# A change to a kernel

A Trainium2 kernel in Tile. Each change is traced through the code before it is run; then its result is given, and at the end why.

## The inputs

From the reference program:

~~~python
D_MODEL = 2048
BATCH = 1
SEQ = 256
DEPTH = 1
D_MIX = D_MODEL
DA_WIDTH = D_MIX // 2
DA_HEADS = 8
DA_HEAD_V = DA_WIDTH // DA_HEADS
DA_HEAD_QK = DA_HEAD_V // 2
GLA_WIDTH = D_MIX - DA_WIDTH
GLA_HEADS = 4
GLA_KEY_DIM = GLA_WIDTH // 2
GLA_HEAD_K = GLA_KEY_DIM // GLA_HEADS
GLA_HEAD_V = GLA_WIDTH // GLA_HEADS
GLA_GATE_RANK = 16
GLA_GATE_NORMALIZER = 16.0
GLA_CHUNK = 64
Q_BLOCK = 128
D_FF = ((8 * D_MODEL // 3 + 255) // 256) * 256
CONV_WIDTH = 3
NORM_EPS = 1e-6
N_MOD = 6
PROJ_SIZES = (DA_WIDTH, DA_WIDTH, DA_WIDTH,
              GLA_KEY_DIM, GLA_KEY_DIM, GLA_WIDTH,
              GLA_WIDTH, GLA_GATE_RANK)
N_PROJ = sum(PROJ_SIZES)
PROJ_SPLITS = tuple(int(s) for s in np.cumsum(PROJ_SIZES)[:-1])
kernel_name = "hybrid_diffattn_gla_convffn_adaln"
_drawn_inputs = setup_inputs
def setup_inputs(seed: int = 0) -> dict:
    key = jax.random.key(seed)
    ks = jax.random.split(key, 20)
    n = jax.random.normal
    f = jnp.float32
    return {
        "x": n(ks[0], (BATCH, SEQ, D_MODEL), f),
        "c": n(ks[1], (BATCH, D_MODEL), f),
        "w_ada": n(ks[2], (DEPTH, D_MODEL, N_MOD * D_MODEL), f) * D_MODEL ** -0.5,
        "b_ada": n(ks[3], (DEPTH, N_MOD * D_MODEL), f) * 0.02,
        "g_mix_norm": 1.0 + 0.02 * n(ks[4], (DEPTH, D_MODEL), f),
        "w_in": n(ks[5], (DEPTH, D_MODEL, N_PROJ), f) * D_MODEL ** -0.5,
        "diff_lambda": 0.1 * n(ks[6], (DEPTH, 4, DA_HEAD_QK), f),
        "g_diff_subln": 1.0 + 0.02 * n(ks[7], (DEPTH, DA_HEAD_V), f),
        "w_gk_up": n(ks[8], (DEPTH, GLA_GATE_RANK, GLA_KEY_DIM), f) * GLA_GATE_RANK ** -0.5,
        "b_gk": 0.02 * n(ks[9], (DEPTH, GLA_KEY_DIM), f),
        "g_gla_norm": 1.0 + 0.02 * n(ks[10], (DEPTH, GLA_HEAD_V), f),
        "w_o": n(ks[11], (DEPTH, D_MIX, D_MODEL), f) * D_MIX ** -0.5,
        "g_ffn_norm": 1.0 + 0.02 * n(ks[12], (DEPTH, D_MODEL), f),
        "w_up": n(ks[13], (DEPTH, D_MODEL, 2 * D_FF), f) * D_MODEL ** -0.5,
        "w_conv": n(ks[14], (DEPTH, CONV_WIDTH, D_FF), f) * CONV_WIDTH ** -0.5,
        "b_conv": 0.02 * n(ks[15], (DEPTH, D_FF), f),
        "w_down": n(ks[16], (DEPTH, D_FF, D_MODEL), f) * D_FF ** -0.5,
        "g_final": 1.0 + 0.02 * n(ks[17], (D_MODEL,), f),
    }
def setup_inputs(seed=0):
    import zlib
    import numpy as np
    out = dict(_drawn_inputs(seed))
    spreads = {}
    factors = {'g_mix_norm': 4.398,
     'g_diff_subln': 62.624,
     'b_gk': 23.42,
     'g_gla_norm': 31.189,
     'g_ffn_norm': 13.275,
     'b_conv': 21.309,
     'g_final': 23.784}
    for name, (base, spread) in spreads.items():
        noise = np.random.default_rng([zlib.crc32(name.encode()), seed]).standard_normal(out[name].shape)
        drawn = base * np.exp(spread * noise) if base else spread * noise
        out[name] = __import__('jax').numpy.asarray(drawn.astype(out[name].dtype))
    for name, factor in factors.items():
        out[name] = (out[name] * factor).astype(out[name].dtype)
    return out
~~~

## The kernel

This version passes the check below. Parts that the changes do not touch are left out, as marked.

~~~python
import math
from contextlib import ExitStack
import concourse.bass as bass
from concourse import mybir
from concourse._compat import with_exitstack
F32 = mybir.dt.float32
F32R = mybir.dt.float32r
BF16 = mybir.dt.bfloat16
U8 = mybir.dt.uint8
AF = mybir.ActivationFunctionType
ALU = mybir.AluOpType
AX = mybir.AxisListType
P = 128
T = 256
NTB = T // P
D = 2048
KT = D // P
KGROUPS = (2, 4, 4, 6)
DA_HEADS = 8
GLA_HEADS = 4
D_FF = 5632
NCH = D_FF // 512
FT = D_FF // P
EPS = 1e-6
DA_SCALE = 64 ** -0.5
GLA_SCALE = 128 ** -0.5
LAM_INIT = 0.8 - 0.6 * math.exp(-0.3 * 0)
NLEV = 7
R_K, R_LAST, R_LATER, R_WO, R_SP, R_UP = 1.2, 0.8, 0.5, 0.5, 1.0, 0.2
F_GLA, F_DA0, F_DA1 = 1.8, 1.5, 1.6
TAIL_O = 0
UGROUPS = (4, 4, 8)
NSP = 7
NK = 9
FIRST_PE = (1, 3, 15)
C_DQ, C_DK, C_DV, C_GQ, C_GK, C_GV, C_GG, C_LOW = 0, 1024, 2048, 3072, 3584, 4096, 5120, 6144
@with_exitstack
def tile_decoder_layer(
    ctx: ExitStack, tc, x, c, w_ada, b_ada, g_mix_norm, w_in, diff_lambda, g_diff_subln,
    w_gk_up, b_gk, g_gla_norm, w_o, g_ffn_norm, w_up, w_conv, b_conv, w_down, g_final, out,
):
    nc = tc.nc
    PSUM = bass.MemoryType.PSUM
    V, A, G, PE = nc.vector, nc.scalar, nc.gpsimd, nc.tensor
    const = ctx.enter_context(tc.tile_pool(name="const", bufs=1))
    xpool = ctx.enter_context(tc.tile_pool(name="xpool", bufs=1))
    accp = ctx.enter_context(tc.tile_pool(name="accp", bufs=2))
    stage = ctx.enter_context(tc.tile_pool(name="stage", bufs=1))
    ktp = ctx.enter_context(tc.tile_pool(name="ktp", bufs=8))
    RAW, WH, WL = 5, 3, 3
# ... lines 51 to 54 left out
    w_down_v = w_down[0].rearrange("(kt p) n -> p kt n", p=P)
    def kt_tile(name):
        return ktp.tile([P, 2, 2, T], F32R, tag="kt", name=name)
    bg, credit, rate = [], [0.0], [0.0]
    fg, fcredit, frate = [], [0.0], [0.0]
    def fstep():
        while fg:
            if next(fg[0], "end") != "end":
                return
            fg.pop(0)
    def fdrain():
        while fg:
            fstep()
    def step():
        while bg:
            if next(bg[0][1], "end") != "end":
                return
            bg.pop(0)
    def drain(name):
        while any(n == name for n, _ in bg):
            step()
    def load_unit(view, kt, c0):
        credit[0] += rate[0]
        while credit[0] >= 1.0:
            credit[0] -= 1.0
            step()
        fcredit[0] = fcredit[0] + frate[0] if fg else 0.0
        while fcredit[0] >= 1.0:
            fcredit[0] -= 1.0
            fstep()
        raw = stage.tile([P, 2, 512], F32, tag="raw", name="raw", bufs=RAW)
        nc.sync.dma_start(out=raw, in_=view[:, kt:kt + 2, c0:c0 + 512])
        h = stage.tile([P, 2, 512], F32R, tag="wh", name="wh", bufs=WH)
        l = stage.tile([P, 2, 512], F32R, tag="wl", name="wl", bufs=WL)
        A.activation(h, raw, AF.Copy)
        V.tensor_tensor(l, raw, h, op=ALU.subtract)
        return h, l
    def b_block(ps, view, c0, kts, xt, first, last, done=None, tail=0):
        units = kts[::2]
        groups = [[kt] for kt in units[:len(units) - tail]] + ([units[-tail:]] if tail else [])
        for gi, group in enumerate(groups):
            ws = [(kt, *load_unit(view, kt, c0)) for kt in group]
            seq = [(kt, h, l, j, m) for kt, h, l in ws for j in range(2) for m in range(4)]
            if len(group) > 1:
                seq.sort(key=lambda x: x[4] // 2)
            for kt, h, l, j, m in seq:
                k = kt + j
                ms = slice(m * P, (m + 1) * P)
                for i, (w, xx) in enumerate(((h, 0), (h, 1), (l, 0))):
                    PE.matmul(
                        ps[:, m * T:(m + 1) * T], w[:, j, ms], xt[k][:, xx, :],
                        start=(first and k == kts[0] and m % 2 == 0 and i == 0),
                        stop=(last and k == kts[-1] and m % 2 == 1 and i == 2),
                        skip_group_check=True,
                    )
                if done and k == kts[-1] and m % 2:
                    done(m - 1)
                    done(m)
    def a_block(ps, view, c0, kts, xt, first, last, tbs=(0, 1)):
        for kt in kts[::2]:
            h, l = load_unit(view, kt, c0)
            for j in range(2):
                k = kt + j
                for tb in tbs:
                    tsl = slice(tb * P, (tb + 1) * P)
                    for i, (w, xx) in enumerate(((h, 0), (l, 0), (h, 1))):
                        PE.matmul(
                            ps[:, tb * 512:(tb + 1) * 512], xt[k][:, xx, tsl], w[:, j, :],
                            start=(first and k == kts[0] and i == 0),
                            stop=(last and k == kts[-1] and i == 2),
                            skip_group_check=True,
                        )
    ident = const.tile([P, P], F32, name="ident")
    G.memset(ident, 0.0)
    G.affine_select(out=ident, in_=ident, compare_op=ALU.not_equal, fill=1.0, base=0,
                    pattern=[[-1, P]], channel_multiplier=1)
    ones = const.tile([P, P], F32, name="ones")
    V.memset(ones, 1.0)
    EPSN = {P: 0, T: 1, D: 2}
    epsn = const.tile([P, 3], F32, name="epsn")
    for n, i in EPSN.items():
        V.memset(epsn[:, i:i + 1], n * EPS)
    def exp_ln_tables():
        tc.keep_in_program_order(A.preload_act_table_set("natural_log_exp_and_others"))
    def rsqrt_m2(dst, src, n, t):
        A.activation(dst, src, AF.Ln, bias=epsn[:, EPSN[n]:EPSN[n] + 1])
        A.activation(dst, dst, AF.Exp, scale=-0.5)
        V.tensor_tensor(t, dst, dst, op=ALU.mult)
        V.scalar_tensor_tensor(t, src, n * EPS, t, op0=ALU.add, op1=ALU.mult)
        V.scalar_tensor_tensor(dst, t, -3.0, dst, op0=ALU.add, op1=ALU.mult)
    vecs = [c[0], g_mix_norm[0], g_ffn_norm[0]]
    cols = const.tile([P, 3 * KT], F32, name="cols")
    bcol = const.tile([P, 6 * KT], F32, name="bcol")
    nconv = const.tile([P, 4, FT], F32, name="nconv")
    xT = xpool.tile([P, KT, T], F32, name="xT")
    s2 = const.tile([P, KT], F32, name="s2")
    sh2 = const.tile([P, KT], F32, name="sh2")
    gt1 = const.tile([P, KT], F32, name="gt1")
    gt2 = const.tile([P, KT], F32, name="gt2")
    w_ada4 = w_ada_v.rearrange("p kt (s n) -> p kt s n", n=D)
    CK, GM, GF = 0, KT, 2 * KT
    def ada_gen(segs, width, c0, finish, psp, on_pe=()):
        n = width * len(segs)
        per = 1024 // n
        acc = accp.tile([P, n], F32, tag="acc", name="acc")
        ps, began = None, False
        n_end = sum(k in on_pe for k in (KT - 2, KT - 1)) // 2 * 2
        if on_pe:
            ps = psp().tile([P, 512], F32, tag="ms", name="ps_mod")
        def columns(src, col):
            for i in range(n // P):
                PE.matmul(ps[:, i:i + 1], src[:, i * P:(i + 1) * P], col, start=(not began and i == 0),
                          stop=False, skip_group_check=True)
        for kt in range(0, KT, per):
            raw = stage.tile([P, per, n], F32, tag="raw", name="raw_a", bufs=RAW)
# ... lines 170 to 185 left out
            if kt + per == KT - n_end or kt + per == KT and not n_end:
                if not on_pe:
                    ps = psp().tile([P, 512], F32, tag="ms", name="ps_mod")
# ... lines 189 to 192 left out
    def mod_cols(s_out, sh_out, seg, g_off, k0, n):
        def finish(ps):
            a, b = k0, k0 + n
            V.tensor_tensor(sh_out[:, a:b], ps[:, 0:n], bcol[:, seg * KT + a:seg * KT + b], op=ALU.add)
            V.tensor_tensor(s_out[:, a:b], ps[:, n:2 * n],
                            bcol[:, (seg + 1) * KT + a:(seg + 1) * KT + b], op=ALU.add)
            V.scalar_tensor_tensor(s_out[:, a:b], s_out[:, a:b], 1.0, cols[:, g_off + a:g_off + b],
                                   op0=ALU.add, op1=ALU.mult)
        return finish
    def gate_cols(dst, seg, hf):
        def finish(ps):
            V.tensor_tensor(dst[:, hf * 8:(hf + 1) * 8], ps[:, 0:8],
                            bcol[:, seg * KT + hf * 8:seg * KT + (hf + 1) * 8], op=ALU.add)
        return finish
    def norm_T(tmp, rst, s_col, sh_col, k0, name, gran):
        res = kt_tile(name)
        val = tmp.tile([P, 2, T], F32, tag="xv", name="xv", bufs=2)
        for j in range(0, 2, gran):
            js = slice(j, j + gran)
            V.tensor_tensor(val[:, js], xT[:, k0 + j:k0 + j + gran],
                            rst.unsqueeze(1).to_broadcast([P, gran, T]), op=ALU.mult)
            for i in range(j, j + gran):
                k = k0 + i
                A.activation(val[:, i], val[:, i], AF.Identity, scale=s_col[:, k:k + 1], bias=sh_col[:, k:k + 1])
            A.activation(res[:, 0, js], val[:, js], AF.Copy)
            V.tensor_tensor(res[:, 1, js], val[:, js], res[:, 0, js], op=ALU.subtract)
        return [res[:, :, i] for i in range(2)]
    p1 = ExitStack()
    c1 = p1.enter_context(tc.tile_pool(name="c1", bufs=1))
    prj = p1.enter_context(tc.tile_pool(name="prj", bufs=1))
    t1 = p1.enter_context(tc.tile_pool(name="t1", bufs=1))
    psm = p1.enter_context(tc.tile_pool(name="psm", bufs=2, space=PSUM))
    pss = p1.enter_context(tc.tile_pool(name="pss", bufs=4, space=PSUM))
    tc.keep_in_program_order(A.preload_act_table_set("silu_and_others"))
    colst = t1.tile([3 * KT, P], F32, tag="w4", name="colst", bufs=3)
    bst = t1.tile([6 * KT, P], F32, tag="w4", name="bst", bufs=3)
    for i, v in enumerate(vecs):
        (nc.sync, nc.scalar, nc.scalar)[i].dma_start(
            out=colst[i * KT:(i + 1) * KT], in_=v.rearrange("(r p) -> r p", p=P))
    nc.scalar.dma_start(out=bst, in_=b_ada[0].rearrange("(r p) -> r p", p=P))
    ps = pss.tile([P, 512], F32, tag="ms", name="ps_cols")
    PE.transpose(ps[:, 0:3 * KT], colst, ident[0:3 * KT, 0:3 * KT])
    V.tensor_copy(cols, ps[:, 0:3 * KT])
    A.activation(cols[:, CK:CK + KT], cols[:, CK:CK + KT], AF.Silu)
    exp_ln_tables()
    V.tensor_scalar(cols[:, GM:GM + 2 * KT], cols[:, GM:GM + 2 * KT], -0.5 * math.sqrt(D), None, op0=ALU.mult)
    ps = pss.tile([P, 512], F32, tag="ms", name="ps_bcol")
    PE.transpose(ps[:, 0:6 * KT], bst, ident[0:6 * KT, 0:6 * KT])
    A.activation(bcol, ps[:, 0:6 * KT], AF.Copy)
    xtok = [[ktp.tile([P, D // 2], F32, tag="kt", name=f"xtok{tb}{hf}") for hf in range(2)] for tb in range(NTB)]
    for tb in range(NTB):
        for hf in range(2):
            nc.scalar.dma_start(out=xtok[tb][hf], in_=x[0, tb * P:(tb + 1) * P, hf * 1024:(hf + 1) * 1024])
    s1 = c1.tile([P, KT], F32, name="s1")
    sh1 = c1.tile([P, KT], F32, name="sh1")
    causal = c1.tile([P, NTB, T], BF16, name="causal")
    wlowh = c1.tile([P, KT, 16], F32R, name="wlowh")
    wlowl = c1.tile([P, KT, 16], F32R, name="wlowl")
    gdiff = c1.tile([P, P], F32, name="gdiff")
    ggla = c1.tile([P, T], F32, name="ggla")
    lam2 = c1.tile([P, 2], F32, name="lam2")
    neglam = c1.tile([P, 1], F32, name="neglam")
    identh = c1.tile([P, DA_HEADS, P], BF16, name="identh")
    cmat = c1.tile([P, NLEV + 2, P], F32R, name="cmat")
    masks = c1.tile([P, NLEV, P], U8, name="masks")
    lowT = c1.tile([32, T], F32, name="lowT")
    def setup_consts():
        dlam = t1.tile([P, 6, 64], F32, tag="w4", name="dlam", bufs=3)
        dl2 = dlam[:, 4:6]
        wlow = t1.tile([P, KT, 16], F32, tag="w4", name="wlow", bufs=3)
        cz = t1.tile([P, NTB, T], F32, tag="w4", name="cz", bufs=3)
        nc.scalar.dma_start(out=wlow, in_=w_in_v[:, :, C_LOW:C_LOW + 16])
        nc.scalar.dma_start(out=gdiff, in_=g_diff_subln[0].partition_broadcast(P))
        nc.scalar.dma_start(out=ggla, in_=g_gla_norm[0].partition_broadcast(P))
        nc.scalar.dma_start(out=dlam[:, 0:4], in_=diff_lambda[0].partition_broadcast(P))
        A.activation(wlowh, wlow, AF.Copy)
        V.tensor_tensor(wlowl, wlow, wlowh, op=ALU.subtract)
        V.tensor_scalar(gdiff, gdiff, -0.5 * (1.0 - LAM_INIT) * math.sqrt(P), None, op0=ALU.mult)
        V.tensor_scalar(ggla, ggla, -0.5 * GLA_SCALE * math.sqrt(T), None, op0=ALU.mult)
        G.memset(lowT, 1.0)
        V.tensor_tensor(dl2, dlam[:, 0:4:2], dlam[:, 1:4:2], op=ALU.mult)
        V.tensor_reduce(lam2, dl2, axis=AX.X, op=ALU.add)
        A.activation(lam2, lam2, AF.Exp)
        V.tensor_tensor(neglam, lam2[:, 1:2], lam2[:, 0:1], op=ALU.subtract)
        V.tensor_scalar(neglam, neglam, -LAM_INIT, None, op0=ALU.add)
        for tb in range(NTB):
            G.iota(cz[:, tb], pattern=[[1, T]], base=-tb * P, channel_multiplier=-1,
                   allow_small_or_imprecise_dtypes=True)
            G.affine_select(out=cz[:, tb], in_=cz[:, tb], compare_op=ALU.is_ge, fill=-1e30,
                            base=tb * P, pattern=[[-1, T]], channel_multiplier=1)
        V.tensor_copy(causal, cz)
        for h in range(DA_HEADS):
            V.tensor_scalar(identh[:, h], ident, 2.0 ** -(h + 1) / DA_SCALE, None, op0=ALU.mult)
        for l in range(NLEV + 2):
            cf = t1.tile([P, P], F32, tag="w4", name="cf", bufs=3)
            G.memset(cf, 1.0)
            if l < NLEV:
                h = 1 << l
                nb = P // (2 * h)
                v = cf.rearrange("p (n two h) -> p n two h", two=2, h=h)
                f, s = v[:, :, 0, :], v[:, :, 1, :]
# ... lines 294 to 308 left out
        for l in range(NLEV):
            h = 1 << l
            nb = P // (2 * h)
            mf = t1.tile([P, P], F32, tag="w4", name="mf", bufs=3)
# ... lines 313 to 315 left out
            G.affine_select(out=s, in_=s, compare_op=ALU.is_ge, fill=0.0, base=0,
                            pattern=[[-2 * h, nb], [0, h]], channel_multiplier=1)
            G.affine_select(out=s, in_=s, compare_op=ALU.is_ge, fill=0.0, base=h - 1,
                            pattern=[[2 * h, nb], [0, h]], channel_multiplier=-1)
            V.tensor_copy(masks[:, l], mf)
    BLOCKS = [
        ("gk", C_GK, True), ("gq", C_GQ, True), ("gv0", C_GV, False), ("gv1", C_GV + 512, False),
        ("gg0", C_GG, False), ("gg1", C_GG + 512, False),
        ("dq0", C_DQ, True), ("dk0", C_DK, True), ("dv0", C_DV, False),
        ("dq1", C_DQ + 512, True), ("dk1", C_DK + 512, True), ("dv1", C_DV + 512, False),
    ]
    BLOCKS, LATER = BLOCKS[:NK], BLOCKS[NK:]
    pj = {n: prj.tile([P, 1024], F32, name=f"pj_{n}") for n, _, _ in BLOCKS}
    def silu_gates():
        for hp in range(2):
            A.activation(pj[f"gg{hp}"], pj[f"gg{hp}"], AF.Silu)
        exp_ln_tables()
        for hp in range(2):
            gv = pj[f"gg{hp}"].rearrange("p (a b) -> p a b", b=T)
            V.tensor_tensor(gv, gv, ggla.unsqueeze(1).to_broadcast([P, 4, T]), op=ALU.mult)
    lsh = c1.tile([P, NTB, 512], F32R, name="lsh")
    lsl = c1.tile([P, NTB, 512], F32R, name="lsl")
    def log_decay():
        wgk = t1.tile([32, 512], F32, tag="w4", name="wgk", bufs=3)
        G.memset(wgk, 0.0)
        nc.scalar.dma_start(out=wgk[0:16], in_=w_gk_up[0])
        nc.scalar.dma_start(out=wgk[16:17], in_=b_gk[0:1, :])
        for tb in range(NTB):
            ps = pss.tile([P, 512], F32, tag="ms", name="ps_z")
            PE.matmul(ps, lowT[:, tb * P:(tb + 1) * P], wgk, start=True, stop=True)
            e = t1.tile([P, 512], F32, tag="w4", name="lse", bufs=3)
            m = t1.tile([P, 512], F32, tag="w4", name="lsm", bufs=3)
            A.activation(e, ps, AF.Abs)
            V.tensor_scalar(m, ps, 0.0, None, op0=ALU.min)
            A.activation(e, e, AF.Exp, scale=-1.0)
            A.activation(e, e, AF.Ln, bias=1.0)
            V.tensor_tensor(m, m, e, op=ALU.subtract)
            A.activation(lsh[:, tb], m, AF.Copy)
            V.tensor_tensor(lsl[:, tb], m, lsh[:, tb], op=ALU.subtract)
    def finish_T(ps, dst, xi):
        n = ps.shape[1] // T
        pv = ps.rearrange("p (n t) -> p n t", t=T)
        A.activation(dst[:, 0, xi:xi + n], pv, AF.Copy)
        V.tensor_tensor(dst[:, 1, xi:xi + n], pv, dst[:, 0, xi:xi + n], op=ALU.subtract)
    Ws, gates_ready = {}, []
    def gla_a(hd):
        hp, hh = hd // 2, hd % 2
        if hd % 2 == 0:
            W = [t1.tile([P, 4, NTB, P], F32, tag=f"W{i}", name=f"W{i}") for i in range(2)]
        else:
            W = [prj.tile([P, 4, NTB, P], F32, tag=f"pj_{n}", name=f"W_{n}") for n in ("dk1", "dv1")]
        hsl = slice(hd * P, (hd + 1) * P)
        for tb in range(NTB):
            for half in range(2):
                ps = pss.tile([P, 512], F32, tag="ms", name="ps_e")
# ... lines 371 to 390 left out
        for tb, src in ((0, kv), (1, qv)):
# ... lines 392 to 394 left out
    def gla_b(hd):
        W = Ws[hd]
# ... lines 397 to 399 left out
        at = t1.tile([P, 3, P], F32, tag="at", name="at", bufs=2)
        a01 = at[:, 0:2]
        for e in range(0, NLEV + 1, 2):
            ps = pss.tile([P, 512], F32, tag="ms", name="ps_a")
# ... lines 404 to 417 left out
        pc = pss.tile([P, 512], F32, tag="ms", name="ps_c")
# ... lines 419 to 421 left out
        po = pss.tile([P, 512], F32, tag="ms", name="ps_o")
# ... lines 423 to 427 left out
        ss, rr, rt = (t1.tile([P, NTB], F32, tag=f"ogs{i}", name=f"ogs{i}", bufs=2) for i in range(3))
        sq = t1.tile([P, T], F32, tag="ogq", name="ogq", bufs=2)
        for tb in range(NTB):
# ... lines 431 to 436 left out
        for tb in range(NTB):
# ... lines 438 to 440 left out
    def gla_T(hd):
        hp, hh = hd // 2, hd % 2
        mixT[4 + hd] = kt_tile(f"mixT{4 + hd}")
        pt = pss.tile([P, 512], F32, tag="ms", name="ps_t")
        for i in range(2):
            for tb in range(NTB):
                c0 = tb * 512 + hh * T + i * P
                PE.transpose(pt[:, i * T + tb * P:i * T + (tb + 1) * P], pj[f"gg{hp}"][:, c0:c0 + P], ident)
        finish_T(pt, mixT[4 + hd], 0)
    da_st = {}
    def da_a(h):
        b, hb = h // 4, h % 4
        q, k = pj[f"dq{b}"], pj[f"dk{b}"]
        st = t1.tile([P, NTB, 8], F32, tag="st", name="st", bufs=3)
        pt = prj.tile([P, NTB, 2, T], F32, tag=("pj_gv0", "pj_gv1")[h % 2], name="pt")
        ps = [pss.tile([P, 512], F32, tag="ms", name=f"ps_s{m}") for m in range(2)]
# ... lines 457 to 475 left out
    def da_b(h):
# ... lines 477 to 479 left out
        pd_ps = pss.tile([P, 512], F32, tag="ms", name="ps_pd")
        V.reciprocal(st[:, :, 4:6], st[:, :, 2:4])
        V.scalar_tensor_tensor(st[:, :, 6:7], st[:, :, 5:6], neglam[:, 0:1], st[:, :, 2:3],
                               op0=ALU.mult, op1=ALU.mult)
        for tb in range(NTB):
            n = (tb + 1) * P
            V.scalar_tensor_tensor(ptile[:, tb, 0, 0:n], ptile[:, tb, 1, 0:n], st[:, tb, 6:7],
                                   ptile[:, tb, 0, 0:n], op0=ALU.mult, op1=ALU.add)
        for i, (tb, kb) in enumerate(((0, 0), (1, 0), (1, 1))):
            PE.transpose(pd_ps[:, i * P:(i + 1) * P], ptile[:, tb, 0, kb * P:(kb + 1) * P], ident)
        pdT = t1.tile([P, 3, P], F32, tag="at", name="pdT", bufs=2)
        A.activation(pdT, pd_ps[:, 0:384].rearrange("p (a b) -> p a b", b=P), AF.Copy)
        yield
        po = pss.tile([P, 512], F32, tag="ms", name="ps_od")
        v0, v1 = (v[:, tb * 512 + hb * P:tb * 512 + (hb + 1) * P] for tb in range(2))
        PE.matmul(po[:, 0:P], pdT[:, 0], v0, start=True, stop=True, skip_group_check=True)
        PE.matmul(po[:, P:2 * P], pdT[:, 1], v0, start=False, stop=False, skip_group_check=True)
        PE.matmul(po[:, P:2 * P], pdT[:, 2], v1, start=False, stop=True, skip_group_check=True)
        yield
        o = pj[f"dq{b}"][:, hb * T:(hb + 1) * T].rearrange("p (t n) -> p t n", t=NTB)
        sq = t1.tile([P, P], F32, tag="odq", name="odq", bufs=1)
        ss, rr, rt = (t1.tile([P, NTB], F32, tag=f"ods{i}", name=f"ods{i}", bufs=2) for i in range(3))
        for tb in range(NTB):
            A.activation(sq, po[:, tb * P:(tb + 1) * P], AF.Square, scale=st[:, tb, 4:5],
                         accum_out=ss[:, tb:tb + 1])
        rsqrt_m2(rr, ss, P, rt)
        V.tensor_tensor(rr, rr, st[:, :, 4], op=ALU.mult)
        for tb in range(NTB):
            V.scalar_tensor_tensor(o[:, tb], po[:, tb * P:(tb + 1) * P], rr[:, tb:tb + 1], gdiff,
                                   op0=ALU.mult, op1=ALU.mult)
        yield
    def da_T(hp):
        b, hb = hp // 2, hp % 2 * 2
        mixT[hp] = kt_tile(f"mixT{hp}")
        pt = pss.tile([P, 512], F32, tag="ms", name="ps_ot")
        for i in range(2):
            for tb in range(NTB):
                c0 = (hb + i) * T + tb * P
                PE.transpose(pt[:, i * T + tb * P:i * T + (tb + 1) * P], pj[f"dq{b}"][:, c0:c0 + P], ident)
        finish_T(pt, mixT[hp], 0)
    psp = [pss]
    def get_ps():
        return psp[0]
    KG = [list(range(sum(KGROUPS[:g]), sum(KGROUPS[:g + 1]))) for g in range(len(KGROUPS))]
    for k0 in range(0, KT, 2):
# ... lines 525 to 532 left out
    def steps(n):
        for _ in range(n):
            step()
    mixT = [None] * (KT // 2)
    def both(*gens):
        gens = list(gens)
        while gens:
            for g in list(gens):
                if next(g, "end") == "end":
                    gens.remove(g)
                else:
                    yield
    def gla():
        for hd in range(GLA_HEADS + 1):
            yield from both(*([gla_b(hd - 1)] if hd else []), *([gla_a(hd)] if hd < GLA_HEADS else []))
    def da(b):
        hs = list(range(4 * b, 4 * b + 4))
        for i in range(5):
            yield from both(*([da_b(hs[i - 1])] if i else []), *([da_a(hs[i])] if i < 4 else []))
            if b and i and i % 2 == 0:
                da_T(hs[i - 1] // 2)
                yield
    hT = []
    def need(kts):
        while len(hT) <= kts[-1]:
            k = len(hT)
            drain(f"ada1_{k}")
            hT.extend(norm_T(t1, rst1, s1, sh1, k, f"hT{k}", 1 if k == 0 else 2))
    def in_block(bi, ps, kts, first, last):
        n, c0, tr = BLOCKS[bi]
        need(kts)
        (b_block if tr else a_block)(ps, w_in_v, c0, kts, hT, first, last)
        if bi != 1:
            return
        if kts[0] == 0:
            setup_consts()
        pl = pss.tile([P, 512], F32, tag="ms", name="ps_low")
        for k in kts:
            for i, (w, xx) in enumerate(((wlowh, 0), (wlowh, 1), (wlowl, 0))):
                PE.matmul(pl[0:16, 0:T], w[:, k, :], hT[k][:, xx, :],
                          start=(k == kts[0] and i == 0), stop=(k == kts[-1] and i == 2))
        if kts[0] == 0:
            A.activation(lowT[0:16], pl[0:16, 0:T], AF.Copy)
        else:
            V.tensor_tensor(lowT[0:16], pl[0:16, 0:T], lowT[0:16], op=ALU.add)
    steps(5)
    rst1 = c1.tile([P, T], F32, name="rst1")
    rst2 = const.tile([P, T], F32, name="rst2")
    ps_r = pss.tile([P, 512], F32, tag="ms", name="ps_r")
    for tb in range(NTB):
        sq = t1.tile([P, D // 2], F32, tag="w4", name="sq", bufs=3)
        sqa = c1.tile([P, 4], F32, name="sqa", bufs=2)
        for hf in range(2):
            tc.keep_in_program_order(
                A.activation(sq, xtok[tb][hf], AF.Square, accum_out=sqa[:, hf:hf + 1]))
        V.tensor_tensor(sqa[:, 0:1], sqa[:, 0:1], sqa[:, 1:2], op=ALU.add)
        rsqrt_m2(sqa[:, 2:3], sqa[:, 0:1], D, sqa[:, 3:4])
        dg = t1.tile([P, P], F32, tag="w4", name="dg", bufs=3)
        V.tensor_scalar(dg, ident, sqa[:, 2:3], None, op0=ALU.mult)
        PE.matmul(ps_r[:, tb * P:(tb + 1) * P], ones, dg, start=True, stop=True)
    A.activation(rst1, ps_r[:, 0:T], AF.Copy)
    for k in range(0, KT, 2):
        ps = pss.tile([P, 512], F32, tag="ms", name="ps_xT")
        for j in range(2):
            for tb in range(NTB):
                PE.transpose(ps[:, j * T + tb * P:j * T + (tb + 1) * P],
                             xtok[tb][k // 8][:, (k % 8 + j) * P:(k % 8 + j + 1) * P], ident)
        A.activation(xT[:, k:k + 2], ps.rearrange("p (a b) -> p a b", b=T), AF.Copy)
    need([1])
    for g, kts in enumerate(KG):
        last = g == len(KG) - 1
        rate[0] = R_LAST if last else R_K
        def open_block(bi):
            ps = psm.tile([P, 1024], F32, tag="mm", name="ps_mm")
            if g:
                A.activation(ps, pj[BLOCKS[bi][0]], AF.Copy)
            return ps
# ... lines 610 to 633 left out
    fg.append(da(0))
    rate[0] = R_LATER
    for n, c0, tr in LATER:
        if n == "dk1":
            while len(fg) > 1:
                fstep()
            frate[0] = F_DA0
        pj[n] = prj.tile([P, 1024], F32, tag=f"pj_{n}", name=f"pj_{n}")
        ps = psm.tile([P, 1024], F32, tag="mm", name="ps_mm")
        (b_block if tr else a_block)(ps, w_in_v, c0, list(range(KT)), hT, True, True)
        A.activation(pj[n], ps, AF.Copy)
    fdrain()
    for hd in range(GLA_HEADS):
# ... lines 647 to 649 left out
    fg.append(da(1))
    frate[0] = F_DA1
    drain("gt1")
    KO = list(range(8, 16)) + list(range(0, 8))
    ps_q = pss.tile([P, 512], F32, tag="ms", name="ps_q")
    def wo_part(nb, ps, a, b):
        mix = [mixT[k // 2][:, :, k % 2] if mixT[k // 2] is not None else None for k in range(KT)]
        def done(m):
            k = nb * 4 + m
            V.scalar_tensor_tensor(xT[:, k], ps[:, m * T:(m + 1) * T], gt1[:, k:k + 1], xT[:, k],
                                   op0=ALU.mult, op1=ALU.add)
            sq = t1.tile([P, T], F32, tag="ogq", name="sq2", bufs=2)
            A.activation(sq, xT[:, k], AF.Square)
            PE.matmul(ps_q[:, 0:T], ones, sq, start=(k == 0), stop=(k == KT - 1))
        b_block(ps, w_o_v, nb * 512, KO[a:b], mix, a == 0, b == KT, done if b == KT else None,
                TAIL_O if nb == 3 else 0)
    rate[0] = R_WO
    po = [psm.tile([P, 1024], F32, tag="mm", name="ps_o") for _ in range(2)]
    for a, b in ((0, 8), (8, 12), (12, 16)):
        if b == KT:
            fdrain()
        for nb in range(2):
            wo_part(nb, po[nb], a, b)
    for j in range(4):
        cst = t1.tile([FT, P], F32, tag="w4", name="cst", bufs=3)
        src = w_conv[0, j] if j < 3 else b_conv[0]
        nc.scalar.dma_start(out=cst, in_=src.rearrange("(r p) -> r p", p=P))
        ps = pss.tile([P, 512], F32, tag="ms", name="ps_cv")
        PE.transpose(ps[:, 0:FT], cst, ident[0:FT, 0:FT])
        A.activation(nconv[:, j], ps[:, 0:FT], AF.Copy)
    for nb in range(2, 4):
        wo_part(nb, psm.tile([P, 1024], F32, tag="mm", name="ps_o"), 0, KT)
    rate[0] = 0.0
    drain("ada2_0")
    rt2 = t1.tile([P, T], F32, tag="ogq", name="rt2", bufs=2)
    rsqrt_m2(rst2, ps_q[:, 0:T], D, rt2)
    h2T = []
    def need2(tmp, kts):
        while len(h2T) <= kts[-1]:
            k = len(h2T)
            drain(f"ada2_{k // 4}")
            h2T.extend(norm_T(tmp, rst2, s2, sh2, k, f"h2T{k}", 1 if k == 0 else 2))
    UG = [list(range(sum(UGROUPS[:g]), sum(UGROUPS[:g + 1]))) for g in range(len(UGROUPS))]
    need2(t1, UG[0])
    p1.close()
    actp = ctx.enter_context(tc.tile_pool(name="actp", bufs=1))
    t2 = ctx.enter_context(tc.tile_pool(name="t2", bufs=1))
    psm = ctx.enter_context(tc.tile_pool(name="psm2", bufs=3, space=PSUM))
    pss = ctx.enter_context(tc.tile_pool(name="pss2", bufs=2, space=PSUM))
    psp[0] = pss
    spill = [actp.tile([P, 2, 1024], F32, tag=f"act{ch}", name=f"spill{ch}") for ch in range(NSP)]
    def up_block(ch, i, g, kts):
        ps = psm.tile([P, 1024], F32, tag="mm", name="ps_h")
        if g:
            A.activation(ps, spill[ch][:, i], AF.Copy)
        b_block(ps, w_up_v, (D_FF, 0)[i] + ch * 512, kts, h2T, g == 0, True)
        return ps
    for g, kts in enumerate(UG[:-1]):
        rate[0] = R_SP
        for ch in range(NSP):
            for i in range(2):
                if ch == NSP - 1 and i == 1:
                    rate[0] = 0.0
                    need2(t2, UG[g + 1])
                A.activation(spill[ch][:, i], up_block(ch, i, g, kts), AF.Copy)
    act = []
    rate[0] = R_UP
    for ch in range(NCH):
        first, kts = (len(UG) - 1, UG[-1]) if ch < NSP else (0, list(range(KT)))
        gv = up_block(ch, 0, first, kts).rearrange("p (m t) -> p m t", t=T)
        y = t2.tile([P, 4, T], F32, tag="w4", name="y", bufs=3)
        for m in range(4):
            f = ch * 4 + m
            A.activation(y[:, m], gv[:, m], AF.Identity, scale=nconv[:, 2, f:f + 1], bias=nconv[:, 3, f:f + 1])
            for s in (1, 2):
                V.scalar_tensor_tensor(y[:, m, s:T], gv[:, m, 0:T - s], nconv[:, 2 - s, f:f + 1], y[:, m, s:T],
                                       op0=ALU.mult, op1=ALU.add)
        A.activation(y, y, AF.Gelu)
        uv = up_block(ch, 1, first, kts).rearrange("p (m t) -> p m t", t=T)
        V.tensor_tensor(y, uv, y, op=ALU.mult)
        a = actp.tile([P, 2, 4, T], F32R, tag=f"act{ch}", name=f"act{ch}")
        A.activation(a[:, 0], y, AF.Copy)
        V.tensor_tensor(a[:, 1], y, a[:, 0], op=ALU.subtract)
        act += [a[:, :, m] for m in range(4)]
    gfin = [ktp.tile([P, D // 2], F32, tag="kt", name=f"gfin{hf}") for hf in range(2)]
    for hf in range(2):
        nc.scalar.dma_start(out=gfin[hf], in_=g_final[hf * 1024:(hf + 1) * 1024].partition_broadcast(P))
        A.activation(gfin[hf], gfin[hf], AF.Copy, scale=-0.5 * math.sqrt(D))
    z = [[ktp.tile([P, D // 2], F32, tag="kt", name=f"z{tb}{hf}") for hf in range(2)] for tb in range(NTB)]
    exp_ln_tables()
    ssq3 = const.tile([P, NTB, 4], F32, name="ssq3")
    ss3, rst3, rt3 = (const.tile([P, NTB], F32, name=n) for n in ("ss3", "rst3", "rt3"))
    KD = list(range(FT))
    for nb in range(4):
        ps = psm.tile([P, 1024], F32, tag="mm", name="ps_d")
        b_block(ps, w_down_v, nb * 512, KD, act, True, True)
        if nb == 0:
            rate[0] = 0.0
            drain("gt2")
        csl = slice(nb % 2 * 512, (nb % 2 + 1) * 512)
        for m in range(4):
            k = nb * 4 + m
            V.scalar_tensor_tensor(xT[:, k], ps[:, m * T:(m + 1) * T], gt2[:, k:k + 1], xT[:, k],
                                   op0=ALU.mult, op1=ALU.add)
        for tb in range(NTB):
            pt = pss.tile([P, 512], F32, tag="ms", name="ps_y")
            for m in range(4):
                PE.transpose(pt[:, m * P:(m + 1) * P], xT[:, nb * 4 + m, tb * P:(tb + 1) * P], ident)
            sq = t2.tile([P, 512], F32, tag="xv", name="sq3", bufs=2)
            A.activation(sq, pt, AF.Square, accum_out=ssq3[:, tb, nb:nb + 1])
            V.tensor_tensor(z[tb][nb // 2][:, csl], pt, gfin[nb // 2][:, csl], op=ALU.mult)
    for tb in range(NTB):
        V.tensor_reduce(ss3[:, tb:tb + 1], ssq3[:, tb], axis=AX.X, op=ALU.add)
        rsqrt_m2(rst3[:, tb:tb + 1], ss3[:, tb:tb + 1], D, rt3[:, tb:tb + 1])
        for hf in range(2):
            hs = slice(hf * 1024, (hf + 1) * 1024)
            zz = z[tb][hf]
            if hf == 0:
                V.tensor_scalar(zz, zz, rst3[:, tb:tb + 1], None, op0=ALU.mult)
            else:
                A.activation(zz, zz, AF.Copy, scale=rst3[:, tb:tb + 1])
            (nc.sync, nc.scalar)[hf].dma_start(out=out[0, tb * P:(tb + 1) * P, hs], in_=zz)
_INS = ['x', 'c', 'w_ada', 'b_ada', 'g_mix_norm', 'w_in', 'diff_lambda', 'g_diff_subln', 'w_gk_up', 'b_gk',
        'g_gla_norm', 'w_o', 'g_ffn_norm', 'w_up', 'w_conv', 'b_conv', 'w_down', 'g_final']
_OUTS = [((1, 256, 2048), 'float32')]
def kernel(**inputs):
# ... lines 776 to 779 left out
    from concourse.bass_utils import run_bass_kernel_spmd as _run
    nc = _bacc.Bacc("TRN2", target_bir_lowering=False, num_devices=1)
    arrays, args = {}, []
    for name in _INS:
        a = _np.ascontiguousarray(inputs[name])
        arrays[f"in_{name}_dram"] = a
        args.append(nc.dram_tensor(f"in_{name}_dram", a.shape, _mybir.dt.from_np(a.dtype), kind="ExternalInput").ap())
    for i, (shape, dtype) in enumerate(_OUTS):
        dt = _mybir.dt.from_np(_np.dtype(dtype))
        args.append(nc.dram_tensor(f"out_{i}_dram", shape, dt, kind="ExternalOutput").ap())
# ... lines 790 to 795 left out
~~~

## The check

Each version is built for the chip and then run in the instruction-level simulator with its race detector on. The run must end, and the outputs must be finite and agree with the reference within bounds. A version can fail by a data race, a semaphore race, a deadlock, NaN or inf, wrong values, a read of memory that it has not written, or a refusal by the build. The simulator fills memory that was never written with NaN and refuses most reads of bytes that still belong to an earlier tile. Tile gives a tile its slot at its first write; tiles of one tag take their slots in the order in which the code first writes them, while other ready work may be reordered; a deadlock over slots is found when the kernel is built.

## Change 1, to the kernel above

~~~diff
--- before.py
+++ after.py
@@ -26,9 +26,10 @@
 GLA_SCALE = 128 ** -0.5
 LAM_INIT = 0.8 - 0.6 * math.exp(-0.3 * 0)
 NLEV = 7
-R_K, R_LAST, R_LATER, R_WO, R_SP, R_UP = 1.2, 0.8, 0.5, 0.5, 1.0, 0.2
-F_GLA, F_DA0, F_DA1 = 1.8, 1.5, 1.6
-TAIL_O = 0
+R_K, R_LAST, R_LATER, R_WO, R_SP, R_UP = 1.2, 0.8, 0.5, 0.5, 1.05, 0.25
+F_GLA, F_DA0, F_DA1 = 2.0, 1.5, 1.6
+TAIL_O = 3
+TAIL_D = 2
 UGROUPS = (4, 4, 8)
 NSP = 7
 NK = 9
@@ -91,6 +92,7 @@
         return h, l
     def b_block(ps, view, c0, kts, xt, first, last, done=None, tail=0):
         units = kts[::2]
+        rest = None
         groups = [[kt] for kt in units[:len(units) - tail]] + ([units[-tail:]] if tail else [])
         for gi, group in enumerate(groups):
             ws = [(kt, *load_unit(view, kt, c0)) for kt in group]
@@ -107,9 +109,19 @@
                         stop=(last and k == kts[-1] and m % 2 == 1 and i == 2),
                         skip_group_check=True,
                     )
+                if rest:
+                    rest = (rest[0] - 1, rest[1])
+                    if rest[0] == 0:
+                        rest[1]()
+                        rest = None
                 if done and k == kts[-1] and m % 2:
                     done(m - 1)
-                    done(m)
+                    after = done(m)
+                    if rest:
+                        rest[1]()
+                    rest = (4, after) if after else None
+            if rest and group is groups[-1]:
+                rest[1]()
     def a_block(ps, view, c0, kts, xt, first, last, tbs=(0, 1)):
         for kt in kts[::2]:
             h, l = load_unit(view, kt, c0)
@@ -213,8 +225,12 @@
                             rst.unsqueeze(1).to_broadcast([P, gran, T]), op=ALU.mult)
             for i in range(j, j + gran):
                 k = k0 + i
+                if gran == 1:
+                    A.activation(res[:, 0, i], val[:, i], AF.Identity, scale=s_col[:, k:k + 1],
+                                 bias=sh_col[:, k:k + 1])
                 A.activation(val[:, i], val[:, i], AF.Identity, scale=s_col[:, k:k + 1], bias=sh_col[:, k:k + 1])
-            A.activation(res[:, 0, js], val[:, js], AF.Copy)
+            if gran > 1:
+                A.activation(res[:, 0, js], val[:, js], AF.Copy)
             V.tensor_tensor(res[:, 1, js], val[:, js], res[:, 0, js], op=ALU.subtract)
         return [res[:, :, i] for i in range(2)]
     p1 = ExitStack()
@@ -246,8 +262,7 @@
     s1 = c1.tile([P, KT], F32, name="s1")
     sh1 = c1.tile([P, KT], F32, name="sh1")
     causal = c1.tile([P, NTB, T], BF16, name="causal")
-    wlowh = c1.tile([P, KT, 16], F32R, name="wlowh")
-    wlowl = c1.tile([P, KT, 16], F32R, name="wlowl")
+    wlow2 = c1.tile([P, KT, 32], F32R, name="wlow2")
     gdiff = c1.tile([P, P], F32, name="gdiff")
     ggla = c1.tile([P, T], F32, name="ggla")
     lam2 = c1.tile([P, 2], F32, name="lam2")
@@ -255,7 +270,7 @@
     identh = c1.tile([P, DA_HEADS, P], BF16, name="identh")
     cmat = c1.tile([P, NLEV + 2, P], F32R, name="cmat")
     masks = c1.tile([P, NLEV, P], U8, name="masks")
-    lowT = c1.tile([32, T], F32, name="lowT")
+    lowT = c1.tile([64, T], F32, name="lowT")
     def setup_consts():
         dlam = t1.tile([P, 6, 64], F32, tag="w4", name="dlam", bufs=3)
         dl2 = dlam[:, 4:6]
@@ -265,8 +280,8 @@
         nc.scalar.dma_start(out=gdiff, in_=g_diff_subln[0].partition_broadcast(P))
         nc.scalar.dma_start(out=ggla, in_=g_gla_norm[0].partition_broadcast(P))
         nc.scalar.dma_start(out=dlam[:, 0:4], in_=diff_lambda[0].partition_broadcast(P))
-        A.activation(wlowh, wlow, AF.Copy)
-        V.tensor_tensor(wlowl, wlow, wlowh, op=ALU.subtract)
+        A.activation(wlow2[:, :, 0:16], wlow, AF.Copy)
+        V.tensor_tensor(wlow2[:, :, 16:32], wlow, wlow2[:, :, 0:16], op=ALU.subtract)
         V.tensor_scalar(gdiff, gdiff, -0.5 * (1.0 - LAM_INIT) * math.sqrt(P), None, op0=ALU.mult)
         V.tensor_scalar(ggla, ggla, -0.5 * GLA_SCALE * math.sqrt(T), None, op0=ALU.mult)
         G.memset(lowT, 1.0)
@@ -336,10 +351,11 @@
     lsh = c1.tile([P, NTB, 512], F32R, name="lsh")
     lsl = c1.tile([P, NTB, 512], F32R, name="lsl")
     def log_decay():
-        wgk = t1.tile([32, 512], F32, tag="w4", name="wgk", bufs=3)
+        wgk = t1.tile([64, 512], F32, tag="w4", name="wgk", bufs=3)
         G.memset(wgk, 0.0)
-        nc.scalar.dma_start(out=wgk[0:16], in_=w_gk_up[0])
-        nc.scalar.dma_start(out=wgk[16:17], in_=b_gk[0:1, :])
+        for i in range(2):
+            nc.scalar.dma_start(out=wgk[16 * i:16 * i + 16], in_=w_gk_up[0])
+        nc.scalar.dma_start(out=wgk[32:33], in_=b_gk[0:1, :])
         for tb in range(NTB):
             ps = pss.tile([P, 512], F32, tag="ms", name="ps_z")
             PE.matmul(ps, lowT[:, tb * P:(tb + 1) * P], wgk, start=True, stop=True)
@@ -497,7 +513,7 @@
         PE.matmul(po[:, P:2 * P], pdT[:, 2], v1, start=False, stop=True, skip_group_check=True)
         yield
         o = pj[f"dq{b}"][:, hb * T:(hb + 1) * T].rearrange("p (t n) -> p t n", t=NTB)
-        sq = t1.tile([P, P], F32, tag="odq", name="odq", bufs=1)
+        sq = t1.tile([P, P], F32, tag="odr", name="odq", bufs=1)
         ss, rr, rt = (t1.tile([P, NTB], F32, tag=f"ods{i}", name=f"ods{i}", bufs=2) for i in range(3))
         for tb in range(NTB):
             A.activation(sq, po[:, tb * P:(tb + 1) * P], AF.Square, scale=st[:, tb, 4:5],
@@ -568,13 +584,13 @@
             setup_consts()
         pl = pss.tile([P, 512], F32, tag="ms", name="ps_low")
         for k in kts:
-            for i, (w, xx) in enumerate(((wlowh, 0), (wlowh, 1), (wlowl, 0))):
-                PE.matmul(pl[0:16, 0:T], w[:, k, :], hT[k][:, xx, :],
-                          start=(k == kts[0] and i == 0), stop=(k == kts[-1] and i == 2))
+            for xx in range(2):
+                PE.matmul(pl[0:32, 0:T], wlow2[:, k, :], hT[k][:, xx, :],
+                          start=(k == kts[0] and xx == 0), stop=(k == kts[-1] and xx == 1))
         if kts[0] == 0:
-            A.activation(lowT[0:16], pl[0:16, 0:T], AF.Copy)
+            A.activation(lowT[0:32], pl[0:32, 0:T], AF.Copy)
         else:
-            V.tensor_tensor(lowT[0:16], pl[0:16, 0:T], lowT[0:16], op=ALU.add)
+            V.tensor_tensor(lowT[0:32], pl[0:32, 0:T], lowT[0:32], op=ALU.add)
     steps(5)
     rst1 = c1.tile([P, T], F32, name="rst1")
     rst2 = const.tile([P, T], F32, name="rst2")
@@ -651,6 +667,7 @@
     frate[0] = F_DA1
     drain("gt1")
     KO = list(range(8, 16)) + list(range(0, 8))
+    sqs = t1.tile([P, T], F32, tag="odq", name="sqs", bufs=1)
     ps_q = pss.tile([P, 512], F32, tag="ms", name="ps_q")
     def wo_part(nb, ps, a, b):
         mix = [mixT[k // 2][:, :, k % 2] if mixT[k // 2] is not None else None for k in range(KT)]
@@ -658,9 +675,17 @@
             k = nb * 4 + m
             V.scalar_tensor_tensor(xT[:, k], ps[:, m * T:(m + 1) * T], gt1[:, k:k + 1], xT[:, k],
                                    op0=ALU.mult, op1=ALU.add)
+            if k == 0:
+                A.activation(sqs, xT[:, k], AF.Square)
+                return
             sq = t1.tile([P, T], F32, tag="ogq", name="sq2", bufs=2)
             A.activation(sq, xT[:, k], AF.Square)
-            PE.matmul(ps_q[:, 0:T], ones, sq, start=(k == 0), stop=(k == KT - 1))
+            if k < KT - 2:
+                V.tensor_tensor(sqs, sq, sqs, op=ALU.add)
+            if k == KT - 3:
+                PE.matmul(ps_q[:, 0:T], ones, sqs, start=True, stop=False)
+            if k >= KT - 2:
+                PE.matmul(ps_q[:, 0:T], ones, sq, start=False, stop=(k == KT - 1))
         b_block(ps, w_o_v, nb * 512, KO[a:b], mix, a == 0, b == KT, done if b == KT else None,
                 TAIL_O if nb == 3 else 0)
     rate[0] = R_WO
@@ -731,36 +756,49 @@
         A.activation(a[:, 0], y, AF.Copy)
         V.tensor_tensor(a[:, 1], y, a[:, 0], op=ALU.subtract)
         act += [a[:, :, m] for m in range(4)]
+    exp_ln_tables()
     gfin = [ktp.tile([P, D // 2], F32, tag="kt", name=f"gfin{hf}") for hf in range(2)]
     for hf in range(2):
         nc.scalar.dma_start(out=gfin[hf], in_=g_final[hf * 1024:(hf + 1) * 1024].partition_broadcast(P))
         A.activation(gfin[hf], gfin[hf], AF.Copy, scale=-0.5 * math.sqrt(D))
     z = [[ktp.tile([P, D // 2], F32, tag="kt", name=f"z{tb}{hf}") for hf in range(2)] for tb in range(NTB)]
-    exp_ln_tables()
-    ssq3 = const.tile([P, NTB, 4], F32, name="ssq3")
+    ssq3 = const.tile([P, NTB, 8], F32, name="ssq3")
     ss3, rst3, rt3 = (const.tile([P, NTB], F32, name=n) for n in ("ss3", "rst3", "rt3"))
     KD = list(range(FT))
     for nb in range(4):
         ps = psm.tile([P, 1024], F32, tag="mm", name="ps_d")
-        b_block(ps, w_down_v, nb * 512, KD, act, True, True)
+        def done(m, nb=nb, ps=ps):
+            k = nb * 4 + m
+            V.scalar_tensor_tensor(xT[:, k], ps[:, m * T:(m + 1) * T], gt2[:, k:k + 1], xT[:, k],
+                                   op0=ALU.mult, op1=ALU.add)
+            if m % 2 == 0:
+                return
+            def back():
+                c0 = (k - 1) % 8 * P
+                for tb in range(NTB):
+                    pt = pss.tile([P, 512], F32, tag="ms", name="ps_y")
+                    for j in range(2):
+                        PE.transpose(pt[:, j * P:(j + 1) * P], xT[:, k - 1 + j, tb * P:(tb + 1) * P], ident)
+                    sq = t2.tile([P, T], F32, tag="xv", name="sq3", bufs=2)
+                    def square():
+                        A.activation(sq, pt[:, 0:T], AF.Square, accum_out=ssq3[:, tb, k // 2:k // 2 + 1])
+                    def scale():
+                        V.tensor_tensor(z[tb][nb // 2][:, c0:c0 + T], pt[:, 0:T],
+                                        gfin[nb // 2][:, c0:c0 + T], op=ALU.mult)
+                    for f in ((square, scale), (scale, square))[tb]:
+                        f()
+            return back
+        b_block(ps, w_down_v, nb * 512, KD, act, True, True, done if nb else None, TAIL_D if nb == 3 else 0)
         if nb == 0:
             rate[0] = 0.0
             drain("gt2")
-        csl = slice(nb % 2 * 512, (nb % 2 + 1) * 512)
-        for m in range(4):
-            k = nb * 4 + m
-            V.scalar_tensor_tensor(xT[:, k], ps[:, m * T:(m + 1) * T], gt2[:, k:k + 1], xT[:, k],
-                                   op0=ALU.mult, op1=ALU.add)
-        for tb in range(NTB):
-            pt = pss.tile([P, 512], F32, tag="ms", name="ps_y")
             for m in range(4):
-                PE.transpose(pt[:, m * P:(m + 1) * P], xT[:, nb * 4 + m, tb * P:(tb + 1) * P], ident)
-            sq = t2.tile([P, 512], F32, tag="xv", name="sq3", bufs=2)
-            A.activation(sq, pt, AF.Square, accum_out=ssq3[:, tb, nb:nb + 1])
-            V.tensor_tensor(z[tb][nb // 2][:, csl], pt, gfin[nb // 2][:, csl], op=ALU.mult)
+                back = done(m)
+                if m % 2:
+                    back()
+    V.tensor_reduce(ss3, ssq3, axis=AX.X, op=ALU.add)
+    rsqrt_m2(rst3, ss3, D, rt3)
     for tb in range(NTB):
-        V.tensor_reduce(ss3[:, tb:tb + 1], ssq3[:, tb], axis=AX.X, op=ALU.add)
-        rsqrt_m2(rst3[:, tb:tb + 1], ss3[:, tb:tb + 1], D, rt3[:, tb:tb + 1])
         for hf in range(2):
             hs = slice(hf * 1024, (hf + 1) * 1024)
             zz = z[tb][hf]
~~~

### Trace

1. Hunks in order.
   - Constants: `R_SP`, `R_UP` and `F_GLA` change; `TAIL_O = 3`, `TAIL_D = 2`.
   - `b_block`: a deferred callback `rest`.
   - `norm_T`: for `gran == 1`, `res` comes straight from an Identity activation.
   - `wlowh`/`wlowl` merge into `wlow2` [P,16,32]; `lowT` and `wgk` grow to 64 partitions; three DMAs fill `wgk`.
   - `da_b`: `sq` moves to tag "odr".
   - `in_block`: the low-rank product uses 32 output partitions.
   - `wo_part`: squares are summed in `sqs` (tag "odq"), with three matmuls into `ps_q`.
   - Tail: `exp_ln_tables()` moves earlier, `ssq3` is [P,2,8], `done`/`back` work per column pair, and the final norm runs once for both `tb`.

2. Rates. Does a faster `F_GLA` reach something not yet written? Generators advance in emission order. `da(0)` may start sooner, but it needs dq0, dk0 and dv0, which are among the first nine blocks. Its `da_T` is guarded by `if b and i`, so no "kt" slot is requested while `hT` holds all eight. `while len(fg) > 1` still finishes gla before `pj_dk1` is rewritten. Where gla is appended, and its gate guard, are left out. `R_SP` and `R_UP` act only after `p1.close()`. Later readers sit behind `need2` and `drain("gt2")`, so earlier stepping only brings those writes forward.

3. `b_block` with single-unit groups, last unit, j=1. At m=1, `done(0)` and `done(1)` run, giving `rest=(4, after)`. At m=2 the count is 3, at m=3 it is 2. Then `done(2)` and `done(3)` run, the old `rest[1]()` is called, and a new one is set. After the loop, `group is groups[-1]` calls it. No callback is lost or doubled. In wo, `done` returns None, so `rest` stays None.

4. Tail groups. With `TAIL_O=3`, eight units give five singles and a group of three. Three `wh` and three `wl` tiles live at once: exactly WH=3 and WL=3. Can the third load wait for ever? The slots it needs belong to earlier singles, whose matmuls precede it and need nothing from it. `raw` has five slots and is released by the cast and subtract. The stable sort puts m=0,1 of all units first (12 entries, the last being k=kts[-1], m=1), then m=2,3. Bank 0 of `ps` is complete when `done(0)` and `done(1)` read it; the remaining matmuls write bank 1. Start marks fall in the first single at m=0 and m=2, one per bank. `TAIL_D=2`: 22 units give 20 singles and a pair, eight entries per half; `back` fires four entries into the second half, and the last one after the loop.

5. `norm_T`, gran 1. `res[:,0,i]` reads `val` before the in-place activation overwrites it, and Tile tracks that write-after-read. Then `val - res` captures the remainder. For gran 2 the old Copy remains. The split is unchanged in value.

6. Low-rank gate. Rows 0:16 of `pl` are Wh·(h0+h1), rows 16:32 Wl·(h0+h1). `wgk` repeats `w_gk_up` on rows 0:16 and 16:32, so the product sums both and gains only the small Wl·h1 term. The bias sits on row 32, where `lowT` holds 1.0 from the memset; rows 33:63 are ones times zeros. The memset in `setup_consts` precedes the `lowT[0:32]` write in `in_block`. Is a name left dangling? Both visible users of `wlowh`/`wlowl` are replaced; part of `setup_consts` is left out. Operands start at partition 0, and only DMAs start at 16 and 32. The halves of `wlow2` are written before the matmuls.

7. `sqs`. Call order is k=0..15 over nb 0..3. k=0 writes it, k=1..13 add, and at k=13 the matmul opens `ps_q` with start; 14 and 15 add, with stop at 15. All sixteen squares are counted once. Does the early `tile()` take a slot? The first write is at k=0, after `fdrain()`, and `ps_q` is first written later than before, so it holds a PSUM slot for less time. Tag "odq" has no other visible user.

8. Phase-one space in bytes.
   - Outside p1: const 3776, xT 16384, accumulators 8192 (n=1024, two slots), stage 45056, ktp 32768: 106176.
   - c1 22656; prj 12×4096 = 49152.
   - Visible t1: w4 12288, W 8192, at 3072, ogq 2048, xv 4096, odq 1024, odr 512, small tiles 576: 31808.
   - Sum 209792 against about 208 KiB (224 KiB less the 16 KiB scratch the Trainium skill gives for SBUF). About 3,000 remain; the change adds about 1 KiB.

   Tags in the left-out lines of `gla_a`, `gla_b` and `da_a` are unseen, so the complete total cannot be formed. The printed lines fit. `wlow2` equals the two tiles it replaces, and `lowT` and `wgk` keep their bytes per partition.

9. `done`/`back` in the last projection. `nb` and `ps` are bound as defaults, and `k` belongs to each call. For k=1, c0=0; k=3, 256; k=5, 512; k=7, 768; k=9 returns to 0 in `z[tb][1]`. All 1024 columns of each z tile are written before the scaling. `ssq3` index k//2 covers 0..7 for both `tb`. `square` and `scale` close over loop variables but run at once. For nb=0 `done` runs only after `drain("gt2")`, so `gt2` is written.

10. PSUM and PE order there. Pools: psm2 3×2 banks plus pss2 2, eight in all. A `back` transpose waits for the VectorE update of xT, which waits only for earlier work. The third `pt` waits for readers of an earlier one, which are emitted earlier and wait on nothing later. Do ScalarE and VectorE collide reading one `pt`? The Trainium skill says reads by two engines in one bank × quadrant collide, but Tile orders same-bank accesses of two engines. `pt[:,0:256]` is fully covered by two transposes. `sq3` shrinks within its "xv" slot.

11. Final norm and tables. `tensor_reduce` of [P,2,8] along X gives [P,2]; `rsqrt_m2` takes [P,2] with the same D bias column. The table preload now follows the last Gelu and is held in program order; later functions are Copy, Square, Ln and Exp.

12. Weighing. No certain fault appears. The residual risk is space from unseen tags. The riskiest new access is the interleaved `back` reading xT and its reused `pt`, closed by VectorE's `xT[:, k]` update preceding `return back` and by tracked slot release. The forecast is that it passes.

Verdict before the run: it passes the check (chance of passing: 88 in 100).

### Result

The version passed the check.

## Why change 1 passed

A near version read memory that it had not written, or went out of bounds:

~~~text
RuntimeError: Attempt to read data for sbuf tensor ssq3_11339 (id: 1381) accessed memory that's partially uninitialized
~~~

From that version to this one:

~~~diff
--- before.py
+++ after.py
@@ -117,7 +117,8 @@
                 if done and k == kts[-1] and m % 2:
                     done(m - 1)
-                    rest = (4, done(m))
-                    if not rest[1]:
-                        rest = None
+                    after = done(m)
+                    if rest:
+                        rest[1]()
+                    rest = (4, after) if after else None
             if rest and group is groups[-1]:
                 rest[1]()
~~~

The easiest place to break is `b_block`'s single `rest` slot. For `nb` 1 and 2 the tail is 0, so the last unit's groups are single. At m=1 `rest` becomes `(4, after)`. The matmul entries m=2 and m=3 bring it only to 2 before the second pair is done. The pair of lines `if rest:` / `rest[1]()` runs the first `back` there, and the check after the group runs the second.

The near version wrote `rest = (4, done(m))` over the pending entry, so the first `back` was dropped. By the index `k // 2` that leaves `ssq3` columns 2 (k=5) and 4 (k=9) unwritten for both `tb`, and the matching 256 columns of `z`. For `nb == 3`, `TAIL_D = 2` puts eight entries between the two pairs, so nothing was dropped; `nb == 0` calls `back()` directly.

The message names `ssq3` as "partially uninitialized". The reader is likely `V.tensor_reduce(ss3, ssq3, ...)`; the message does not name the instruction or the columns. The rule is the check's: a version can fail by a read of memory that it has not written. Before the change every `nb` filled its column inline.

On a chip. No chip run of this version is shown, and a pass in the simulator leaves that open.

The trace in hindsight. Step 3 decided it: its counts of 4, 3 and 2, then the call of the old `rest[1]()`, recount correctly and are exactly what the near version lacked. Step 9's coverage of indices 0..7 depends on that call. Step 12 named a different access, `back` reading xT and `pt`, as riskiest; it is closed too. Step 8's printed total of 209792 bytes, about 3,000 short of the limit of about 208 KiB, recounts; the full total rested on left-out lines, and the result settles that the build found space. Step 2's gla timing also rested on left-out lines; the pass settles it for the simulator only.

To carry over. When a change defers a callback in one pending slot with a countdown, count the loop entries between two settings of the slot for each grouping, and check that a pending callback is run before it is overwritten.
